# A change to a kernel

A Trainium2 kernel in raw Bass. Each change is traced through the code before it is run; then its result is given, and at the end why.

## The inputs

From the reference program:

~~~python
D_MODEL = 2048
BATCH = 1
SEQ = 256
DEPTH = 1
MLA_HEADS = 8
MLA_NOPE = 128
MLA_ROPE = 64
MLA_V = 128
KV_RANK = 512
ROPE_THETA = 10000.0
MLA_WIDTH = MLA_HEADS * MLA_V
DIFF_HEADS = 8
DIFF_QK = 64
DIFF_V = 2 * DIFF_QK
DIFF_WIDTH = DIFF_HEADS * DIFF_V
Q_BLOCK = 128
EPS = 1e-6
NEG_INF = -1e30
SPLITS = (
    MLA_HEADS * (MLA_NOPE + MLA_ROPE),
    KV_RANK,
    MLA_ROPE,
    DIFF_HEADS * 2 * DIFF_QK,
    DIFF_HEADS * 2 * DIFF_QK,
    DIFF_WIDTH,
    MLA_WIDTH,
    DIFF_WIDTH,
    D_MODEL,
    D_MODEL,
)
IN_WIDTH = sum(SPLITS)
kernel_name = "hybrid_mla_diffattn_gated_block"
_drawn_inputs = setup_inputs
def setup_inputs(seed: int = 0) -> dict:
    key = jax.random.key(seed)
    ks = jax.random.split(key, 20)
    f32 = jnp.float32
    def w(k, shape, fan_in, mult=1.0):
        return jax.random.normal(k, shape, f32) * (mult * fan_in ** -0.5)
    def gain(k, shape):
        return 1.0 + 0.02 * jax.random.normal(k, shape, f32)
    x = jax.random.normal(ks[0], (BATCH, SEQ, D_MODEL), f32)
    c = jax.random.normal(ks[1], (BATCH, D_MODEL), f32)
    positions = jnp.broadcast_to(jnp.arange(SEQ, dtype=jnp.int32)[None, :], (BATCH, SEQ))
    return {
        "x": x,
        "c": c,
        "positions": positions,
        "w_ada": w(ks[2], (DEPTH, D_MODEL, 3 * D_MODEL), D_MODEL, 0.2),
        "b_ada": 0.01 * jax.random.normal(ks[3], (DEPTH, 3 * D_MODEL), f32),
        "g_pre": gain(ks[4], (DEPTH, D_MODEL)),
        "w_in": w(ks[5], (DEPTH, D_MODEL, IN_WIDTH), D_MODEL),
        "g_kv": gain(ks[6], (DEPTH, KV_RANK)),
        "w_ukv": w(ks[7], (DEPTH, KV_RANK, MLA_HEADS * (MLA_NOPE + MLA_V)), KV_RANK),
        "lambda_q1": 0.1 * jax.random.normal(ks[8], (DEPTH, DIFF_QK), f32),
        "lambda_k1": 0.1 * jax.random.normal(ks[9], (DEPTH, DIFF_QK), f32),
        "lambda_q2": 0.1 * jax.random.normal(ks[10], (DEPTH, DIFF_QK), f32),
        "lambda_k2": 0.1 * jax.random.normal(ks[11], (DEPTH, DIFF_QK), f32),
        "g_subln": gain(ks[12], (DEPTH, DIFF_V)),
        "w_o_mla": w(ks[13], (DEPTH, MLA_WIDTH, D_MODEL), MLA_WIDTH),
        "w_o_diff": w(ks[14], (DEPTH, DIFF_WIDTH, D_MODEL), DIFF_WIDTH),
        "w_out": w(ks[15], (DEPTH, D_MODEL, D_MODEL), D_MODEL),
        "g_post": gain(ks[16], (DEPTH, D_MODEL)),
    }
def setup_inputs(seed=0):
    import zlib
    import numpy as np
    out = dict(_drawn_inputs(seed))
    spreads = {}
    factors = {'b_ada': 4.638,
     'g_pre': 8.0,
     'g_kv': 8.0,
     'lambda_q1': 3.606,
     'lambda_k1': 193.784,
     'lambda_q2': 200.0,
     'g_subln': 143.095,
     'g_post': 80.458,
     'lambda_k2': 3.066}
    for name, (base, spread) in spreads.items():
        noise = np.random.default_rng([zlib.crc32(name.encode()), seed]).standard_normal(out[name].shape)
        drawn = base * np.exp(spread * noise) if base else spread * noise
        out[name] = __import__('jax').numpy.asarray(drawn.astype(out[name].dtype))
    for name, factor in factors.items():
        out[name] = (out[name] * factor).astype(out[name].dtype)
    return out
~~~

## The kernel

This version passes the check below. Parts that the changes do not touch are left out, as marked.

~~~python
from contextlib import ExitStack
import math
import concourse.bass as bass
from concourse import mybir
F32 = mybir.dt.float32
F32R = mybir.dt.float32r
BF16 = mybir.dt.bfloat16
I32 = mybir.dt.int32
ALU = mybir.AluOpType
ACT = mybir.ActivationFunctionType
AX_X = mybir.AxisListType.X
P = 128
D = 2048
SEQ = 256
TOK = SEQ // P
KT = D // P
CH = 512
# ... lines 18 to 44 left out
def make_jobs():
    jobs = [("kr", 0), ("gate", 1), ("vd", 0), ("gate", 2), ("vd", 1), ("gate", 3)]
    jobs += [("ukv", i) for i in range(4)]
    jobs += [("qd", 0), ("qd", 1), ("kd", 0), ("kd", 1)]
    for n in range(4):
        jobs += [("mm", n), ("wom", n)]
    for n in range(4):
        jobs += [("md", n), ("wod", n)]
    jobs += [("wout", n) for n in range(4)]
    return jobs
PERIODS = [
    [(("vd", 0), (0,)), 0, (("vd", 1), (0,)), 1, (("gate", 0), (0,)), 2],
    [(("gate", 1), (0, 1)), 0, (("gate", 2), (0, 1)), 1, 2],
    [(("gate", 3), (0, 1, 2)), 0, (("vd", 0), (1, 2)), 1, 2],
    [(("ckv", 0), (0, 1, 2, 3)), 0, (("vd", 1), (1, 2, 3)), 1, 2],
    [(("gate", 0), (1, 2, 3, 4)), 0, (("gate", 1), (2, 3, 4)), 1, 2],
    [(("gate", 2), (2, 3, 4, 5)), 0, (("gate", 3), (3, 4, 5)), 1, 2],
    [(("vd", 0), (3, 4, 5, 6)), 0, (("vd", 1), (4, 5, 6)), 1, 2],
    [(("ckv", 0), (4, 5, 6, 7)), 0, (("gate", 0), (5, 6, 7)), 1, 2],
]
VISITS = [(j, *step) for j, period in enumerate(PERIODS) for step in period if not isinstance(step, int)]
# ... lines 66 to 72 stand in the diff
                 lambda_q1, lambda_k1, lambda_q2, lambda_k2, g_subln,
                 w_o_mla, w_o_diff, w_out, g_post, out):
    pieces = []
    start, end = {}, {}
    visit_end = []
    first_part = []
    for j, period in enumerate(PERIODS):
        first_part.append([])
        for step in period:
            if isinstance(step, int):
                first_part[j].append(len(pieces))
                start.setdefault(step, len(pieces))
                end[step] = len(pieces)
                pieces.append((step, "q", step, j, j == 0, j == KT // 2 - 1))
            else:
                pairs = step[1]
                for i in pairs:
                    first_part[j].append(len(pieces))
                    pieces.append((None, "early", len(visit_end), i, i == pairs[0], i == pairs[-1]))
# ... lines 92 to 94 left out
    for a, (kind, n) in enumerate(make_jobs(), start=3):
# ... lines 96 to 101 left out
    NP = len(pieces)
    first_piece = lambda kind, n: start[acc_of[kind, n]]
    last_piece = lambda kind, n: end[acc_of[kind, n]]
# ... lines 105 to 108 left out
    def piece_source(kind, n, i):
# ... lines 110 to 113 left out
        w, col = {"ukv": (w_ukv, n * CH), "wom": (w_o_mla, n * CH), "wod": (w_o_diff, n * CH),
                  "wout": (w_out, n * CH)}.get(kind) or (w_in, in_cols[kind] + n * CH)
        return w[0, 2 * i * P:2 * (i + 1) * P, col:col + CH].rearrange("(t p) n -> p t n", p=P)
    pe_after = {p: [] for p in range(-1, NP)}
    act_after = {p: [] for p in range(-1, NP)}
    dve_after = {p: [] for p in range(-1, NP)}
    with ExitStack() as ctx:
        KB = 1024
# ... lines 122 to 125 left out
        def sb(name, shape, dt, offset=None):
            size = 4 if dt != BF16 else 2
            for s in shape[1:]:
                size *= s
            if offset is None:
                offset = room((size + 31) // 32 * 32)
            return nc.alloc_sbuf_tensor_at(name, shape, dt, offset=offset)
# ... lines 133 to 135 left out
        room(17 * KB - at[0])
# ... lines 137 to 142 left out
        r_h_hi, r_h_lo, r_o_hi, r_o_lo = room(16 * KB), room(16 * KB), room(16 * KB), room(16 * KB)
        r_a, r_b, r_c = room(32 * KB), room(24 * KB), room(16 * KB)
        h_hi = sb("h_hi", [P, KT, SEQ], F32R, r_h_hi)
        h_lo = sb("h_lo", [P, KT, SEQ], F32R, r_h_lo)
        yg = sb("yg", [P, TOK, D], F32, r_h_hi)
        x_again = sb("x_again", [P, TOK, D], F32, r_h_lo)
        o_hi = sb("o_hi", [P, KT, SEQ], F32R, r_o_hi)
        o_lo = sb("o_lo", [P, KT, SEQ], F32R, r_o_lo)
        xnT = sb("xnT", [P, KT, SEQ], F32, r_o_hi)
        x_tok = sb("x_tok", [P, TOK, D], F32, r_o_lo)
        kr_tok = sb("kr_tok", [P, TOK, ROPE], F32, r_o_hi + 4 * KB)
        kr_dup = sb("kr_dup", [P, TOK, 2 * ROPE], F32, r_o_hi + 5 * KB)
        rot_a = sb("rot_a", [P, HEADS, HALF], F32, r_o_hi + 6 * KB)
        rot_b = sb("rot_b", [P, HEADS, HALF], F32, r_o_hi + 7 * KB)
        ckvT_hi = sb("ckvT_hi", [P, RANK // P, SEQ], F32R, r_o_hi + 8 * KB)
        ckvT_lo = sb("ckvT_lo", [P, RANK // P, SEQ], F32R, r_o_hi + 12 * KB)
        gate_part_sum = sb("gate_part_sum", [P, 4, TOK, CH], F32, r_o_lo)
        qnT = sb("qnT", [P, HEADS, SEQ], F32, r_a)
        qrT = sb("qrT", [P, HEADS // 2, SEQ], F32, r_a + 8 * KB)
        knT = sb("knT", [P, HEADS, SEQ], F32, r_a + 12 * KB)
        v_mla = sb("v_mla", [P, TOK, HEADS, NOPE], F32, r_a + 20 * KB)
        krT_half = sb("krT_half", [P, 2, SEQ], F32, r_a + 30 * KB)
        merged = sb("merged", [P, TOK, D], F32, r_a)
        post_gain = sb("post_gain", [P, D], F32, r_a + 16 * KB)
# ... lines 167 to 173 stand in the diff
        q_tok = sb("q_tok", [P, TOK, HEADS * QH], F32, r_b)
        qr_tok = sb("qr_tok", [P, TOK, HEADS, ROPE], F32, r_b + 12 * KB)
        lam_in = sb("lam_in", [P, 4, DQK], F32, r_b + 20 * KB)
        angle = sb("angle", [P, 5, TOK * HALF], F32, r_b + 22 * KB)
        lam_prod = sb("lam_prod", [P, 2, DQK], F32, r_b + 23 * KB + 256)
        qdT = sb("qdT", [P, HEADS, SEQ], F32, r_b)
        kdT = sb("kdT", [P, HEADS, SEQ], F32, r_b + 8 * KB)
        v_diff = sb("v_diff", [P, TOK, HEADS * P], F32, r_b + 16 * KB)
        ada_rings = [sb("ada_ring", [P, ADA_RING // 2, 2, 2, 2 * P], F32, r_c),
                     sb("ada_ring2", [P, ADA_RING // 2, 2, 2, 2 * P], F32, r_b)]
        silu_gate = sb("silu_gate", [P, 2, TOK, D // 2], F32, r_c)
        bias_gain = sb("bias_gain", [P, 2, CH], F32, r_c + 4 * KB)
        m_hi = sb("m_hi", [P, KT, SEQ], F32R, r_b)
        m_lo = sb("m_lo", [P, KT, SEQ], F32R, r_b + 16 * KB)
        stage = sb("stage", [P, TOK, CH], F32)
        tmp = sb("tmp", [P, CH], F32)
        ada_acc = sb("ada_acc", [P, 2, CH], F32)
        r_p = room(2 * 2 * KEYS * 4 + KEYS * 4 + TOK * P * 4)
        probs = sb("probs", [P, 2, 2, KEYS], F32, r_p)
        probsT = sb("probsT", [P, KEYS], F32, r_p + 4 * KEYS * 4)
        o_gated = sb("o_gated", [P, TOK, P], F32, r_p + 5 * KEYS * 4)
        vd_part = sb("vd_part", [P, 2, TOK, CH], F32, r_p)
# ... lines 196 to 198 left out
        vec_rows = sb("vec_rows", [P, P], F32, r_a)
        ident = sb("ident", [P, P], F32)
# ... lines 201 to 221 left out
        sums = sb("sums", [P, 2, 4], F32)
        recip = sb("recip", [P, 2, 4], F32)
        lam_dot = sb("lam_dot", [P, 2], F32)
        lam_exp = sb("lam_exp", [P, 2], F32)
        lam = sb("lam", [P, 1], F32)
        assert at[0] <= 229368, at[0]
        ps = ctx.enter_context(nc.psum_tensor("ps", [P, 8, CH], F32))
        def sem(name):
            return ctx.enter_context(nc.semaphore(name))
        raw_in = [sem(f"raw_in{i}") for i in range(RING)]
        ada_in = [sem(f"ada_in{i}") for i in range(ADA_RING)]
        gate_in = [sem(f"gate_in{i}") for i in range(2)]
        hi_done, lo_done, piece_used = sem("hi_done"), sem("lo_done"), sem("piece_used")
        x_in = [sem(f"x_in{t}") for t in range(TOK)]
        vec_in, pos_in, pos_row_in, lam_ld = sem("vec_in"), sem("pos_in"), sem("pos_row_in"), sem("lam_ld")
        consts = sem("consts")
        cols_T, cols_ready = sem("cols_T"), sem("cols_ready")
        x_sq, rstd_ready, diag_ready = sem("x_sq"), sem("rstd_ready"), sem("diag_ready")
# ... lines 240 to 247 stand in the diff
        tr_made, tr_copied = sem("tr_made"), sem("tr_copied")
        angles_ready, cossin_ready = sem("angles_ready"), sem("cossin_ready")
        lam_dots, lam_exps = sem("lam_dots"), sem("lam_exps")
        ckv_sq, ckv_scaled, ckv_hi, ckv_lo = sem("ckv_sq"), sem("ckv_scaled"), sem("ckv_hi"), sem("ckv_lo")
        scores_ready, scores_read, max_ready, exps_done = (
            sem("scores_ready"), sem("scores_read"), sem("max_ready"), sem("exps_done"))
        weights_ready = sem("weights_ready")
        pT_made, pT_copied = sem("pT_made"), sem("pT_copied")
        pv_done, head_sq, o_gated_ready = sem("pv_done"), sem("head_sq"), sem("o_gated_ready")
        oT_made, o_hi_ready, o_lo_ready = sem("oT_made"), sem("o_hi_ready"), sem("o_lo_ready")
        sig_ready, merged_ready = sem("sig_ready"), sem("merged_ready")
        mT_made, m_hi_ready, m_lo_ready = sem("mT_made"), sem("m_hi_ready"), sem("m_lo_ready")
        gate_used, gate_acc_ready, gate_summed, gg_ready, bias_in = (
            sem("gate_used"), sem("gate_acc_ready"), sem("gate_summed"), sem("gg_ready"), sem("bias_in"))
        x_again_in, out_ready, out_done = (
            sem("x_again_in"), sem("out_ready"), sem("out_done"))
        y_made = sem("y_made")
        y_squared = [sem(f"y_squared{t}") for t in range(TOK)]
# ... lines 266 to 277 left out
        by_dve = [a for a in range(3, 3 + len(make_jobs())) if pieces[start[a]][1] in ("vd", "gate", "wom", "wod")]
# ... lines 279 to 281 left out
        def wait_acc_read(eng, a):
            if a in by_dve:
                eng.wait_ge(acc_read_dve, by_dve.index(a) + 1)
            elif pieces[start[a]][1] == "wout":
# ... lines 286 to 288 left out
        MLA0 = last_piece("ukv", 0) + 6
# ... lines 290 to 315 left out
        def _(sp):
            for t in range(TOK):
                sp.dma_start(x_tok[:, t, :], x[0, t * P:(t + 1) * P, :]).then_inc(x_in[t], 16)
            def load_ada(j, q):
                n = j * (KT // 2) + q
                if n >= ADA_RING:
                    sp.wait_ge(ada_used, n - ADA_RING + 1)
                for s in range(2):
                    col = s * D + j * 2 * P
                    sp.dma_start(ada_slot(n)[:, :, s, :],
                                 w_ada[0, 2 * q * P:2 * (q + 1) * P, col:col + 2 * P]
                                 .rearrange("(t p) n -> p t n", p=P)).then_inc(ada_in[n % ADA_RING], 16)
            def load_gate(n, i):
                k = n * (KT // 2) + i
                if k >= 2:
                    sp.wait_ge(gate_used, k - 1)
                    sp.wait_ge(gate_used_pool, k - 1)
                else:
                    sp.wait_ge(pv_done, HEADS)
                col = 2 * D + n * CH
                sp.dma_start(gate_ring[:, k % 2, :].rearrange("p (t n) -> p t n", t=2),
                             w_ada[0, 2 * i * P:2 * (i + 1) * P, col:col + CH]
                             .rearrange("(t p) n -> p t n", p=P)).then_inc(gate_in[k % 2], 16)
            def load_bias_gain(n):
                if n == 0:
                    sp.wait_ge(o_gated_ready, HEADS)
                else:
                    sp.wait_ge(gg_ready, n)
                sp.dma_start(bias_gain[:, 0, :], b_ada[0, 2 * D + n * CH:2 * D + (n + 1) * CH]
                             .partition_broadcast(P)).then_inc(bias_in, 16)
                sp.dma_start(bias_gain[:, 1, :], g_post[0, n * CH:(n + 1) * CH]
                             .partition_broadcast(P)).then_inc(bias_in, 16)
            def load_piece(p, kind, n, i):
                if p >= RING:
                    sp.wait_ge(lo_done, p - RING + 1)
                dst = w_raw[:, p % RING, :]
                dst = dst.rearrange("p (t n) -> p t n", n=ROPE if kind == "kr" else CH)
                sp.dma_start(dst, piece_source(kind, n, i)).then_inc(raw_in[p % RING], 16)
            for q in range(KT // 2):
                if q == KT // 2 - 2:
                    load_piece(0, *pieces[0][1:4])
                load_ada(0, q)
            for p, (a, kind, n, i, first, last) in enumerate(pieces):
                for j, q in ada_before.get(p, ()):
                    load_ada(j, q)
                if p >= 1:
                    load_piece(p, kind, n, i)
                if p == 40:
                    with nc.allow_non_contiguous_dma(reason="256 positions, once"):
                        sp.dma_start(pos_q[:, :], positions[0, :].rearrange("(t p) -> p t", p=P)).then_inc(pos_in, 16)
                if p == 41:
                    sp.dma_start(pos_row[:, :], positions[0, :].partition_broadcast(P)).then_inc(pos_row_in, 16)
                if 42 <= p < 46:
                    v = (lambda_q1, lambda_k1, lambda_q2, lambda_k2)[p - 42]
                    sp.dma_start(lam_in[:, p - 42, :], v[0, :].partition_broadcast(P)).then_inc(lam_ld, 16)
                for k in gate_parts_at.get(p + 1, ()):
# ... lines 372 to 381 stand in the diff
            sp.wait_ge(out_done, 16 * len(OUT_PARTS))
        @block.gpsimd
        def _(pool):
            nc.gpsimd.memset(ident[:, :], 0.0).then_inc(pool_step, 1)
            pool.wait_ge(pool_step, 1)
            nc.gpsimd.affine_select(out=ident[:, :], in_=ident[:, :], compare_op=ALU.not_equal, fill=1.0,
                                    base=0, pattern=[[-1, P]], channel_multiplier=1).then_inc(consts, 1)
            nc.gpsimd.memset(power[:, :], -0.5).then_inc(pool_step, 1)
            nc.gpsimd.memset(ones[:, :], 1.0).then_inc(consts, 1)
            nc.gpsimd.memset(half_rows[:, :], 1.0).then_inc(pool_step, 1)
            nc.gpsimd.memset(causal[:, :], 0.0).then_inc(pool_step, 1)
            nc.gpsimd.memset(causal_far[:, :], 0.0).then_inc(pool_step, 1)
            for i, f in enumerate(ROPE_FREQ):
                fill = nc.gpsimd.memset(freq[:, i:i + 1], f)
            fill.then_inc(consts, 1)
            def inverse_root(k, need, count, width):
                pool.wait_ge(need, count)
                nc.gpsimd.tensor_scalar(variance[:, k, :], sumsq[:, k, :], 1.0 / width, EPS,
                                        ALU.mult, ALU.add).then_inc(var_ready, 1)
# ... lines 401 to 403 left out
            for t in range(TOK):
                pool.wait_ge(x_sq, t + 1)
                nc.gpsimd.tensor_scalar(variance[:, R_X, t:t + 1], sumsq[:, R_X, t:t + 1], 1.0 / D, EPS,
                                        ALU.mult, ALU.add).then_inc(x_var, 1)
# ... lines 408 to 422 left out
            def add_odd_rows(ring, cc, fresh, used, count):
                if fresh:
                    nc.gpsimd.tensor_scalar(ada_acc[:, 1, :], ring, cc, None, ALU.mult).then_inc(used, 1)
                else:
# ... lines 427 to 430 left out
                    nc.gpsimd.tensor_tensor(ada_acc[:, 1, :], ada_acc[:, 1, :], ring, ALU.add).then_inc(used, 1)
            inverse_root(R_CKV, ckv_sq, 1, RANK)
            def head_root(h):
# ... lines 434 to 436 left out
                nc.gpsimd.tensor_scalar(variance[:, k, :], sumsq[:, k, :], 1.0 / P, EPS * SQ_SCALE ** 2,
                                        ALU.mult, ALU.add).then_inc(var_ready, 1)
# ... lines 439 to 443 left out
            def odd_gate_rows(k):
                n, i = k // (KT // 2), k % (KT // 2)
                pool.wait_ge(gate_in[k % 2], 16 * (k // 2 + 1))
                if k == 0:
                    pool.wait_ge(ada_turned, KT // 2)
                if i == 0 and n >= 1:
                    pool.wait_ge(gate_summed, n)
                add_odd_rows(gate_ring[:, k % 2, CH:2 * CH], cols[:, V_C + 2 * i + 1:V_C + 2 * i + 2],
# ... lines 452 to 456 left out
            for t in range(TOK):
                pool.wait_ge(y_sums, t + 1)
                nc.gpsimd.tensor_scalar(variance[:, R_Y, t:t + 1], sumsq[:, R_Y, t:t + 1], 1.0 / D, EPS,
                                        ALU.mult, ALU.add).then_inc(var_ready, 1)
# ... lines 461 to 469 left out
        def act_copy_kr(eng):
            eng.wait_ge(tr_made, G_KR + 1)
            for w in range(2):
                ins = act.activation(krT_half[:, w, :], ps[:, group_bank(G_KR), 0:SEQ], ACT.Copy, scale=half_rows[:, w:w + 1])
# ... lines 474 to 484 left out
        def read_q(n):
            def body(eng, b):
                eng.wait_ge(ada_used, (KT // 2) ** 2)
                for t in range(TOK):
                    ins = act.copy(q_tok[:, t, n * CH:(n + 1) * CH], ps[:, b + t, :])
# ... lines 490 to 499 left out
        def act_silu(n):
            def run(eng):
                if n == 0:
                    eng.wait_ge(early_read, len(VISITS))
                    eng.wait_ge(ada_used, (KT // 2) ** 2)
                else:
                    eng.wait_ge(acc_read_dve, dve_reads("gate", n))
                act.activation(silu_gate[:, n // 2, :, n % 2 * CH:(n % 2 + 1) * CH], gate_part_sum[:, n, :, :],
# ... lines 508 to 537 left out
        def read_sigmoid(k):
            def body(eng, b):
                if k == 0:
                    eng.wait_ge(tr_made, N_GROUPS)
                else:
                    eng.wait_ge(acc_read_dve, dve_reads("wom", k - 1) if k <= 4 else dve_reads("wod", k - 5))
# ... lines 544 to 547 left out
        def act_ckv_hi(eng):
            for g in range(2):
                eng.wait_ge(tr_made, G_CKV + g + 1)
                for b in range(2):
                    k = 2 * g + b
                    ins = act.activation(ckvT_hi[:, k, :], ps[:, 4 + (G_CKV + g) % 4, b * SEQ:(b + 1) * SEQ],
                                         ACT.Copy, scale=cols[:, V_GKV + k:V_GKV + k + 1])
# ... lines 555 to 587 left out
        def act_o_hi(m):
            def run(eng):
                eng.wait_ge(oT_made, m + 1)
                scale = 1.0 if m < HEADS else cols[:, NVEC:NVEC + 1]
                act.activation(o_hi[:, m, :], ps[:, 7, SEQ:2 * SEQ], ACT.Copy, scale=scale).then_inc(o_hi_ready, 1)
# ... lines 593 to 598 left out
        def read_y(n):
            def body(eng):
                b = banks(acc_of["wout", n])
                for t in range(TOK):
                    if t == 0:
                        eng.wait_ge(y_made, n + 1)
                    else:
                        eng.wait_ge(piece_used, end[acc_of["wout", n]] + 1)
# ... lines 607 to 610 left out
        act_junk = sb("act_junk", [P, TOK, CH], F32, r_o_hi)
# ... lines 612 to 622 left out
        for v, visit in enumerate(VISITS):
            if visit[1] not in seen:
                seen.add(visit[1])
                act_after[visit_end[v] + 2].append(act_early(v))
        act_after[last_piece("gate", 1) + 4].append(act_silu(0))
        for n in (1, 2, 3):
            act_after[last_piece("gate", n) + 4].append(act_silu(n))
        for n in range(4):
            act_after[last_piece("ukv", n) + 3].append(act_read(acc_of["ukv", n], read_ukv(n)))
        for k, (kind, n) in enumerate((("qd", 0), ("qd", 1), ("kd", 0), ("kd", 1))):
            act_after[last_piece(kind, n) + 3].append(act_read(acc_of[kind, n], read_qk(k)))
        for n in range(4):
            act_after[last_piece("mm", n) + 3].append(act_read(acc_of["mm", n], read_sigmoid(n)))
            act_after[last_piece("md", n) + 3].append(act_read(acc_of["md", n], read_sigmoid(4 + n)))
            act_after[min(last_piece("wout", n) + 3, NP - 1)].append(read_y(n))
# ... lines 638 to 645 left out
        for n in range(4):
            group_at[G_KN + n] = (last_piece("ukv", n) + 2, last_piece("ukv", n) + 6)
        for k, (kind, n) in enumerate((("qd", 0), ("qd", 1), ("kd", 0), ("kd", 1))):
            for g in range(2):
                group_at[G_D + 2 * k + g] = (last_piece(kind, n) + 2 + 2 * g, last_piece(kind, n) + 5 + 2 * g)
# ... lines 651 to 656 left out
            elif g < G_QR:
                if g == G_CKV:
                    act_after[at_act].append(act_ckv_hi)
                continue
            elif g == G_KR:
                act_after[at_act].append(act_copy_kr)
                continue
            elif g < G_D:
                dst = knT[:, 2 * (g - G_KN):2 * (g - G_KN) + 2, :]
            else:
                k = g - G_D
                dst = (qdT if k < 4 else kdT)[:, 2 * (k % 4):2 * (k % 4) + 2, :]
            act_after[at_act].append(act_copy_group(g, dst))
        for h in range(HEADS):
            s, t, v, g = mla_at[h]
            act_after[s + 5].append(act_exps(h))
            act_after[t + 4].append(act_copy_probs(h))
            act_after[g + 4].append(act_o_hi(h))
            s, t, v, g = diff_at[h]
# ... lines 676 to 682 stand in the diff
        def _(eng):
            eng.dma_start(vec_rows[V_C:V_C + KT, :], c[0, :].rearrange("(r n) -> r n", n=P)).then_inc(vec_in, 16)
            for row, n, v in ((V_SHIFT, 2 * KT, b_ada[0, 0:2 * D]), (V_GPRE, KT, g_pre[0, :]),
                              (V_GKV, RANK // P, g_kv[0, :]), (V_GSUB, 1, g_subln[0, :])):
                eng.dma_start(vec_rows[row:row + n, :], v.rearrange("(r n) -> r n", n=P)).then_inc(vec_in, 16)
            for t in range(TOK):
                eng.wait_ge(x_in[t], 16)
                if t:
                    eng.wait_ge(x_sq, t)
                act.activation(sq_junk[:, :], x_tok[:, t, :], ACT.Square, accum_out=sumsq[:, R_X, t:t + 1]).then_inc(x_sq, 1)
            for g in range(KT // 2 - 2):
                eng.wait_ge(xT_made, g + 1)
                t, k = g // 4, g % 4 * 4
                act.copy(xnT[:, k:k + 4, t * P:(t + 1) * P],
                         ps[:, g, :].rearrange("p (k n) -> p k n", k=4)).then_inc(xT_copied, 1)
            eng.wait_ge(gain_base_ready, 1)
# ... lines 699 to 705 stand in the diff
                for k in (2 * j, 2 * j + 1):
                    act.activation(mod_shift[:, k:k + 1], mod_sums[:, k % 2:k % 2 + 1], ACT.Identity,
                                   bias=cols[:, V_SHIFT + k:V_SHIFT + k + 1])
                    ins = act.activation(mod_gain[:, k:k + 1], mod_sums[:, 2 + k % 2:3 + k % 2], ACT.Identity,
                                         scale=cols[:, V_GPRE + k:V_GPRE + k + 1],
                                         bias=cols[:, V_SCALE + k:V_SCALE + k + 1])
                ins.then_inc(mod_ready, 1)
                eng.wait_ge(mod_ready, j + 1)
                for k in (2 * j, 2 * j + 1):
                    ins = act.activation(h_hi[:, k, :], xnT[:, k, :], ACT.Identity, scale=mod_gain[:, k:k + 1],
                                         bias=mod_shift[:, k:k + 1])
                ins.then_inc(h_hi_ready, 1)
                if j == 0:
                    return
                eng.wait_ge(h_lo_ready, j)
                for b in range(2):
                    k = 2 * j + b
                    ins = act.activation(stage[:, 0, b * SEQ:(b + 1) * SEQ], xnT[:, k, :], ACT.Identity,
# ... lines 724 to 743 left out
        def dve_rope(t, src, dst, heads):
            def run(eng):
# ... lines 746 to 754 left out
                link(eng, dve.tensor_tensor(dst[:, :, HALF:ROPE], a, b, ALU.add))
# ... lines 756 to 764 left out
        def join_kr(eng):
# ... lines 766 to 769 left out
            dve.tensor_tensor(kr_tok[:, :, :], kr_tok[:, :, :], parts[:, :, 0, :], ALU.add).then_inc(kr_ready, 1)
        def kr_rope(eng):
# ... lines 772 to 781 left out
            link(eng, dve.tensor_tensor(twice[:, :, :, HALF:ROPE], wide(a), wide(b), ALU.add))
# ... lines 783 to 799 left out
        def mla_max(h):
            def run(eng):
                eng.wait_ge(scores_ready, h + 1)
                diagonal = ps[:, 4, 0:2 * SEQ].rearrange("p (b n) -> p b n", b=2)[:, :, 0:P]
                link(eng, dve.tensor_tensor(diagonal, diagonal, causal[:, :].unsqueeze(1).to_broadcast([P, 2, P]), ALU.add))
# ... lines 805 to 811 left out
        def add_early(v):
            def run(eng):
# ... lines 814 to 820 left out
                dve.tensor_tensor(dst, part_sum(job), ps[:, 6:8, :], ALU.add).then_inc(early_read, 1)
            return run
        def add_late(job):
            def run(eng):
# ... lines 825 to 827 left out
                part = part_sum(job)
                dst = part if job[0] == "gate" else v_diff[:, :, job[1] * CH:(job[1] + 1) * CH]
                dve.tensor_tensor(dst, part, ps[:, banks(a):banks(a) + TOK, :], ALU.add).then_inc(acc_read_dve, 1)
# ... lines 831 to 855 left out
        def diff_scores(h):
            m = HEADS + h
            def run(eng):
# ... lines 859 to 862 left out
                link(eng, dve.scalar_tensor_tensor(
                    out=dst, in0=dist[:, :].unsqueeze(1).to_broadcast([P, 2, KEYS]),
                    scalar=-SLOPES[h] / DIFF_SCALE, in1=ps[:, 4:6, 0:KEYS], op0=ALU.mult, op1=ALU.add))
# ... lines 866 to 889 left out
        def head_squares(h):
            def run(eng):
                eng.wait_ge(pv_done, HEADS + h + 1)
                link(eng, dve.tensor_scalar(tmp[:, 0:SEQ], ps[:, 7, 0:SEQ], SQ_SCALE, SQ_CLAMP, ALU.mult, ALU.min))
                for t in range(TOK):
                    part = tmp[:, t * P:(t + 1) * P]
                    ins = dve.scalar_tensor_tensor(out=tmp[:, SEQ + t * P:SEQ + (t + 1) * P], in0=part, scalar=-SQ_CLAMP,
                                                   in1=part, op0=ALU.max, op1=ALU.mult,
# ... lines 898 to 910 left out
        def merge_mla(n):
            def run(eng):
# ... lines 913 to 915 left out
                for t in range(TOK):
                    ins = dve.tensor_tensor(merged[:, t, n * CH:(n + 1) * CH], ps[:, banks(a) + t, :],
# ... lines 918 to 920 left out
        def merge_diff(n):
            def run(eng):
                a = acc_of["wod", n]
                eng.wait_ge(piece_used, end[a] + 1)
                eng.wait_ge(acc_read_act, by_act.index(acc_of["md", n]) + 1)
                for t in range(TOK):
                    link(eng, dve.tensor_tensor(stage[:, t, :], ps[:, banks(a) + t, :], stage[:, t, :], ALU.mult))
                    part = merged[:, t, n * CH:(n + 1) * CH]
                    link(eng, dve.tensor_tensor(part, part, stage[:, t, :], ALU.add))
                dve.memset(gain_tmp[:, 0:1], 0.0).then_inc(acc_read_dve, 1)
            return run
        def dve_m_lo(n):
            def run(eng):
                eng.wait_ge(m_hi_ready, n + 1)
                dve.tensor_tensor(m_lo[:, 4 * n:4 * n + 4, :].rearrange("p (b k) s -> p b (k s)", b=2), ps[:, 4:6, :],
                                  m_hi[:, 4 * n:4 * n + 4, :].rearrange("p (b k) s -> p b (k s)", b=2).bitcast(F32),
                                  ALU.subtract).then_inc(m_lo_ready, 1)
            return run
        def add_rows(eng, acc, src, cc, fresh, last, signal):
            if fresh:
                ins = dve.tensor_scalar(acc, src, cc, None, ALU.mult)
            else:
                eng.wait_ge(*last)
                ins = dve.scalar_tensor_tensor(out=acc, in0=src, scalar=cc, in1=acc, op0=ALU.mult, op1=ALU.add)
            ins.then_inc(signal, 1)
        def gate_part(k):
            def run(eng):
# ... lines 948 to 951 left out
                if k == 0:
                    eng.wait_ge(ada_turned, KT // 2)
                add_rows(eng, ada_acc[:, 0, :], gate_ring[:, k % 2, 0:CH], cols[:, V_C + 2 * i:V_C + 2 * i + 1], i == 0,
                         (gate_used, k), gate_used)
            return run
        def join_gate(n):
            def run(eng):
                eng.wait_ge(gate_used, (n + 1) * (KT // 2))
                eng.wait_ge(gate_used_pool, (n + 1) * (KT // 2))
                dve.tensor_tensor(ada_acc[:, 0, :], ada_acc[:, 0, :], ada_acc[:, 1, :], ALU.add).then_inc(gate_joined, 1)
            return run
        def gate_finish(n):
            def run(eng):
                eng.wait_ge(gate_summed, n + 1)
                eng.wait_ge(bias_in, 32 * (n + 1))
                link(eng, dve.tensor_tensor(tmp[:, :], ps[:, 6, :], bias_gain[:, 0, :], ALU.add))
                dve.tensor_tensor(post_gain[:, n * CH:(n + 1) * CH], tmp[:, :], bias_gain[:, 1, :],
# ... lines 969 to 971 left out
        def y_gain(n, tiles):
            def run(eng):
                a = acc_of["wout", n]
                eng.wait_ge(gg_ready, n + 1)
                if n == 0:
                    eng.wait_ge(piece_used, last_piece("md", 3) + 1)
                for t in tiles:
                    eng.wait_ge(y_squared[t], n + 1)
                    ins = dve.tensor_tensor(yg[:, t, n * CH:(n + 1) * CH], ps[:, banks(a) + t, :],
                                            post_gain[:, n * CH:(n + 1) * CH], ALU.mult)
                    ins.then_inc(yg_ready, 1)
                    if n == 3:
                        dve.tensor_reduce(sumsq[:, R_Y, t:t + 1], y_sq[:, t, :], AX_X, ALU.add).then_inc(y_sums, 1)
            return run
        seen = set()
        for v, visit in enumerate(VISITS):
            if visit[1] in seen:
                dve_after[visit_end[v] + 2].append(add_early(v))
            seen.add(visit[1])
        for a in by_dve:
            job = pieces[start[a]][1:3]
            if job[0] in ("vd", "gate"):
                dve_after[end[a] + 2].append(add_late(job))
        dve_after[PH1 + 4].append(scale_ckv)
        dve_after[PH1 + 5].append(q_rope(0))
        dve_after[PH1 + 5].append(join_kr)
        dve_after[PH1 + 6].append(q_rope(1))
        dve_after[PH1 + 7].append(kr_rope)
        dve_after[group_at[G_CKV][1]].append(dve_ckv_lo)
        for h in range(HEADS):
            s, t, v, g = mla_at[h]
            dve_after[s + 4].append(mla_max(h))
            dve_after[v + 4].append(mla_out(h))
            dve_after[g + 4].append(dve_o_lo(h))
            s, t, v, g = diff_at[h]
            dve_after[s + 4].append(diff_scores(h))
            dve_after[s + 8].append(diff_weights(h))
            dve_after[v + 4].append(head_squares(h))
            dve_after[v + 5].append(diff_out(h))
            dve_after[g + 4].append(dve_o_lo(HEADS + h))
# ... lines 1012 to 1020 stand in the diff
            for k in parts:
                dve_after[p].append(gate_part(k))
        @block.vector
        def _(eng):
            def ada_part(j, q):
                n = j * (KT // 2) + q
                if q == 0 and j >= 2:
                    eng.wait_ge(ada_turned, j - 1)
                eng.wait_ge(ada_in[n % ADA_RING], 32 * (n // ADA_RING + 1))
                acc = acc_of_group(j)
                for t, done in ((1, ada_odd), (0, ada_used)):
# ... lines 1032 to 1037 stand in the diff
                    for k in range(2):
                        ins = dve.tensor_scalar(stage[:, 0, k * SEQ:(k + 1) * SEQ], xnT[:, k, :], mod_gain[:, k:k + 1],
                                                mod_shift[:, k:k + 1], ALU.mult, ALU.add)
                    ins.then_inc(h_full_ready, 1)
                    eng.wait_ge(h_hi_ready, 1)
                eng.wait_ge(h_full_ready, j + 1)
                dve.tensor_tensor(h_lo[:, 2 * j:2 * j + 2, :].rearrange("p k s -> p (k s)"), stage[:, 0, :],
                                  h_hi[:, 2 * j:2 * j + 2, :].rearrange("p k s -> p (k s)").bitcast(F32),
                                  ALU.subtract).then_inc(h_lo_ready, 1)
            def angles():
                eng.wait_ge(pos_in, 16)
                eng.wait_ge(consts, 3)
                link(eng, dve.tensor_copy(pos_qf[:, :], pos_q[:, :]))
                ang, k_, r_, s_, c_ = (angle[:, i, :] for i in range(5))
                for t in range(TOK):
                    link(eng, dve.tensor_scalar(ang[:, t * HALF:(t + 1) * HALF], freq[:, :], pos_qf[:, t:t + 1], None,
                                                ALU.mult))
                def turns(dst, src, turn):
                    link(eng, dve.tensor_scalar(dst, src, 1.0 / turn, ROUND_MAGIC, ALU.mult, ALU.add))
                    link(eng, dve.tensor_scalar(dst, dst, ROUND_MAGIC, None, ALU.subtract))
                def less(dst, k, part, src):
                    link(eng, dve.scalar_tensor_tensor(out=dst, in0=k, scalar=-part, in1=src, op0=ALU.mult, op1=ALU.add))
# ... lines 1060 to 1063 left out
                link(eng, dve.tensor_tensor(s_, ang, r_, ALU.add))
# ... lines 1065 to 1067 left out
                link(eng, dve.tensor_tensor(ang, ang, r_, ALU.add))
# ... lines 1069 to 1072 left out
                link(eng, dve.tensor_scalar(c_, c_, -1.0, math.pi / 2, ALU.mult, ALU.add))
                dve.memset(gain_tmp[:, 0:1], 0.0).then_inc(angles_ready, 1)
            def mix_products():
# ... lines 1076 to 1078 left out
                dve.tensor_reduce(lam_dot[:, :], lam_prod[:, :, :], AX_X, ALU.add).then_inc(lam_dots, 1)
            def distances():
# ... lines 1081 to 1088 left out
                for lo in (0, SEQ):
                    link(eng, dve.tensor_tensor(dist[:, lo:lo + P], dist[:, lo:lo + P], causal_far[:, :], ALU.add))
            def mix_weight():
                eng.wait_ge(lam_exps, 1)
                link(eng, dve.scalar_tensor_tensor(out=lam[:, :], in0=lam_exp[:, 0:1], scalar=LAMBDA_INIT,
                                                   in1=lam_exp[:, 1:2], op0=ALU.add, op1=ALU.subtract))
            def make_diag(t):
                eng.wait_ge(x_root, t + 1)
                dve.tensor_scalar(x_diag[:, t, :], ident[:, :], rstd[:, R_X, t:t + 1], None, ALU.mult).then_inc(diag_ready, 1)
# ... lines 1098 to 1101 left out
            dve.scalar_tensor_tensor(out=cols[:, V_SCALE:V_SCALE + KT], in0=cols[:, V_SCALE:V_SCALE + KT], scalar=1.0,
                                     in1=cols[:, V_GPRE:V_GPRE + KT], op0=ALU.add,
# ... lines 1104 to 1115 left out
            for p, (a, kind, n, i, first, last) in enumerate(pieces):
                for j, q in ada_before.get(p, ()):
                    ada_part(j, q)
                eng.wait_ge(hi_done, p + 1)
                if kind == "kr":
                    dve.tensor_tensor(kr_half(p, 1), kr_raw_piece(p), kr_half(p, 0).bitcast(F32),
                                      ALU.subtract).then_inc(lo_done, 1)
                else:
                    dve.tensor_tensor(w_lo[:, p % RING, :], w_raw[:, p % RING, :],
                                      w_hi[:, p % RING, :].bitcast(F32), ALU.subtract).then_inc(lo_done, 1)
                if p in h_after:
                    make_h_lo(h_after[p])
                if p == PH1 - 6:
                    angles()
                if p == PH1 - 3:
                    mix_products()
                if p == mla_at[1][0]:
                    distances()
                if p == mla_at[3][0]:
# ... lines 1135 to 1141 stand in the diff
                eng.wait_ge(y_root, t + 1)
                for tile, part in OUT_PARTS:
                    if tile == t:
                        dve.scalar_tensor_tensor(out=yg[:, t, part], in0=yg[:, t, part], scalar=rstd[:, R_Y, t:t + 1],
                                                 in1=x_again[:, t, part], op0=ALU.mult,
                                                 op1=ALU.add).then_inc(out_ready, 1)
        @block.tensor
        def _(pe):
# ... lines 1150 to 1165 stand in the diff
                if g == G_QN:
                    pe.wait_ge(acc_read_act, 3)
                    pe.wait_ge(early_read, len(VISITS))
                if g == G_QN + 3:
                    pe.wait_ge(kr_ready, 1)
                if g == G_QR:
                    pe.wait_ge(lo_done, PH1 + 7 + 1)
                if g == G_CKV:
                    pe.wait_ge(ckv_scaled, 1)
                if g == G_KR:
                    pe.wait_ge(lo_done, PH1 + 8 + 1)
                if G_KN <= g < G_D:
                    pe.wait_ge(acc_read_act, by_act.index(acc_of["ukv", g - G_KN]) + 1)
                if g >= G_D:
                    kind, n = (("qd", 0), ("qd", 1), ("kd", 0), ("kd", 1))[(g - G_D) // 2]
                    pe.wait_ge(acc_read_act, by_act.index(acc_of[kind, n]) + 1)
                if g >= 4:
                    pe.wait_ge(tr_copied, g - 3 if g < G_KN else g)
                for b in range(2):
                    if g == G_KR and b:
                        break
                    for t in range(TOK):
# ... lines 1188 to 1203 left out
                        ins = tr(ps[:, bank, b * SEQ + t * P:b * SEQ + (t + 1) * P], src, ident[:, :])
                ins.then_inc(tr_made, 1)
            def mla_scores(h):
# ... lines 1207 to 1209 left out
                for t, (lo, keys) in enumerate(((0, P), (P, SEQ))):
                    q = slice(t * P, (t + 1) * P)
                    mm(ps[:, 4, lo:lo + keys], lhsT=qnT[:, h, q], rhs=knT[:, h, 0:keys], start=t == 0, stop=False,
                       skip_group_check=True)
                for t, (lo, keys) in enumerate(((0, P), (P, SEQ))):
                    q = slice(t * P, (t + 1) * P)
# ... lines 1216 to 1228 left out
            def transpose_probs(m):
# ... lines 1230 to 1238 left out
                for k in range(3):
                    ins = tr(ps[:, 6, k * P:(k + 1) * P], probs[:, m % 2, 0, k * P:(k + 1) * P], ident[:, :])
# ... lines 1241 to 1253 left out
            def transpose_out(m):
# ... lines 1255 to 1257 left out
                for t in range(TOK):
                    ins = tr(ps[:, 7, SEQ + t * P:SEQ + (t + 1) * P], o_gated[:, t, :], ident[:, :])
                ins.then_inc(oT_made, 1)
            def transpose_merged(n):
                pe.wait_ge(acc_read_dve, dve_reads("wod", n))
                if n >= 1:
                    pe.wait_ge(m_lo_ready, n)
                for b in range(4):
                    for t in range(TOK):
                        ins = tr(ps[:, 4 + b // 2, b % 2 * SEQ + t * P:b % 2 * SEQ + (t + 1) * P],
                                 merged[:, t, n * CH + b * P:n * CH + (b + 1) * P], ident[:, :])
# ... lines 1269 to 1275 left out
            def turn_kr():
                pe.wait_ge(acc_read_act, by_act.index(acc_of["kr", 0]) + 1)
                pe.wait_ge(early_read, len(VISITS))
                for t in range(TOK):
                    ins = tr(ps[:, 7, t * P:(t + 1) * P], kr_raw[:, t * P:(t + 1) * P], ident[:, :])
# ... lines 1281 to 1290 left out
            for n in range(4):
                pe_after[merge_at[n]].append(lambda n=n: transpose_merged(n))
# ... lines 1293 to 1295 left out
            tr(ps[:, 7, 0:NVEC], vec_rows[0:NVEC, :], ident[0:NVEC, 0:NVEC]).then_inc(cols_T, 1)
# ... lines 1297 to 1310 left out
            for p, (a, kind, n, i, first, last) in enumerate(pieces[:NP - LAST_GROUP]):
# ... lines 1312 to 1319 left out
                if kind == "early" and first:
                    pe.wait_ge(ada_read, sums_until(p))
# ... lines 1322 to 1327 left out
                if kind == "wod" and n == 0 and first:
                    pe.wait_ge(o_lo_ready, 2 * HEADS)
                if kind == "wout" and n == 0:
# ... lines 1331 to 1335 left out
                wide, tiles = CH, 2
                s_hi, s_lo = {"ukv": (ckvT_hi, ckvT_lo), "wom": (o_hi, o_lo), "wod": (o_hi, o_lo),
                              "wout": (m_hi, m_lo)}.get(kind, (h_hi, h_lo))
# ... lines 1339 to 1346 left out
                if kind == "wout" and last:
                    order.sort(key=lambda rt: rt[1])
                for r, t in order:
                    k = 2 * i + r + (HEADS if kind == "wod" else 0)
# ... lines 1351 to 1353 left out
                    q = slice(t * P, (t + 1) * P)
# ... lines 1355 to 1359 left out
                    if kind == "wout" and last and (r, t) == (tiles - 1, 0):
# ... lines 1361 to 1366 left out
            for t in range(TOK):
                q = slice(t * P, (t + 1) * P)
                for p in tail:
                    pe.wait_ge(lo_done, p + 1)
                    for r in range(2):
                        k = 2 * pieces[p][3] + r
                        hi, lo = (w[:, p % RING, r * CH:(r + 1) * CH] for w in (w_hi, w_lo))
# ... lines 1374 to 1399 left out
~~~

## The check

Each version is built for the chip and then run in the instruction-level simulator with its race detector on. The run must end, and the outputs must be finite and agree with the reference within bounds. A version can fail by a data race, a semaphore race, a deadlock, NaN or inf, wrong values, a read of memory that it has not written, or a refusal by the build. The simulator fills memory that was never written with NaN and refuses most reads of bytes that still belong to an earlier tile.

## Change 1, to the kernel above

~~~diff
--- before.py
+++ after.py
@@ -66,7 +66,7 @@
 EARLY_PAIRS = {}
 for _, job, pairs in VISITS:
     EARLY_PAIRS[job] = EARLY_PAIRS.get(job, 0) + len(pairs)
-OUT_PARTS = [(t, part) for t in range(TOK) for part in (slice(0, D // 4), slice(D // 4, D // 2), slice(D // 2, D))]
+OUT_PARTS = [(t, part) for t in range(TOK) for part in [slice(c, c + CH) for c in range(0, D, CH)]]
 LAST_GROUP = 3
 PIECES_OF = {"kr": 1, "ukv": 2, "wom": 4, "wod": 4}
 def hybrid_block(nc, x, c, positions, w_ada, b_ada, g_pre, w_in, g_kv, w_ukv,
@@ -167,7 +167,7 @@
         ckv_part = sb("ckv_part", [P, TOK, CH], F32, r_a + 24 * KB)
         x_diag = sb("x_diag", [P, TOK, P], F32, r_a + KB)
         sq_junk = sb("sq_junk", [P, D], F32, r_a + 8 * KB)
-        sum_junk = sb("sum_junk", [P, 4, TOK, P], F32, r_a + 16 * KB)
+        sum_junk = sb("sum_junk", [P, 4, P], F32, r_a + 16 * KB)
         ada_acc2 = sb("ada_acc2", [P, 2, CH], F32, r_a + 4 * KB)
         kr_raw = sb("kr_raw", [P, SEQ], F32, r_a + 29 * KB)
         gate_ring = sb("gate_ring", [P, 2, PIECE], F32, r_a + 24 * KB)
@@ -240,8 +240,8 @@
         var_ready = sem("var_ready")
         xT_made, xT_copied = sem("xT_made"), sem("xT_copied")
         x_var, x_root = sem("x_var"), sem("x_root")
-        ada_used, ada_turned, ada_read, mod_ready = (
-            sem("ada_used"), sem("ada_turned"), sem("ada_read"), sem("mod_ready"))
+        ada_used, ada_joined, ada_turned, ada_read, mod_ready = (
+            sem("ada_used"), sem("ada_joined"), sem("ada_turned"), sem("ada_read"), sem("mod_ready"))
         gain_base_ready = sem("gain_base_ready")
         h_full_ready, h_hi_ready, h_lo_ready = sem("h_full_ready"), sem("h_hi_ready"), sem("h_lo_ready")
         acc_read_act, acc_read_dve = sem("acc_read_act"), sem("acc_read_dve")
@@ -372,10 +372,11 @@
                     load_gate(k // (KT // 2), k % (KT // 2))
                     if k % (KT // 2) == 4:
                         load_bias_gain(k // (KT // 2))
-                if kind == "wout" and n == 0 and i == 0:
+                if kind == "wout" and n >= 1 and i % 2 == 0 and n < 3:
+                    part = (n - 1) * 4 + i // 2
+                    t, half = part // 4, slice(part % 4 * CH, (part % 4 + 1) * CH)
                     sp.wait_ge(piece_used, last_piece("md", 3) + 1)
-                    for t in range(TOK):
-                        sp.dma_start(x_again[:, t, :], x[0, t * P:(t + 1) * P, :]).then_inc(x_again_in, 16)
+                    sp.dma_start(x_again[:, t, half], x[0, t * P:(t + 1) * P, half]).then_inc(x_again_in, 16)
             for k, (t, part) in enumerate(OUT_PARTS):
                 sp.wait_ge(out_ready, k + 1)
                 sp.dma_start(out[0, t * P:(t + 1) * P, part], yg[:, t, part]).then_inc(out_done, 16)
@@ -676,7 +677,7 @@
             act_after[s + 6].append(act_exps(HEADS + h))
             act_after[t + 4].append(act_copy_probs(HEADS + h))
             act_after[g + 4].append(act_o_hi(HEADS + h))
-        merge_at = [last_piece("wod", n) + 5 for n in range(4)]
+        merge_at = [last_piece("wod", n) + 3 + (n == 3) for n in range(4)]
         for n in range(4):
             act_after[merge_at[n] + 4].append(act_m_hi(n))
         @block.scalar
@@ -699,7 +700,7 @@
             def make_h(j):
                 eng.wait_ge(ada_turned, j + 1)
                 for b in range(4):
-                    ins = act.activation(sum_junk[:, b, :, :], ps[:, 6:8, b * P:(b + 1) * P], ACT.Copy,
+                    ins = act.activation(sum_junk[:, b, :], ps[:, 6, b * P:(b + 1) * P], ACT.Copy,
                                          accum_out=mod_sums[:, b:b + 1])
                 ins.then_inc(ada_read, 1)
                 eng.wait_ge(ada_read, j + 1)
@@ -1012,9 +1013,10 @@
         for n in range(4):
             dve_after[last_piece("wom", n) + 3].append(merge_mla(n))
             dve_after[last_piece("wod", n) + 3].append(merge_diff(n))
-            dve_after[merge_at[n] + 4].append(dve_m_lo(n))
             dve_after[gate_end[n] + 1].append(join_gate(n))
             dve_after[gate_sum_at[n] + 4].append(gate_finish(n))
+        for n in range(4):
+            dve_after[merge_at[n] + 4].append(dve_m_lo(n))
         for n in range(3):
             dve_after[min(last_piece("wout", n) + 3, NP - 1)].append(y_gain(n, range(TOK)))
         for p, parts in gate_parts_at.items():
@@ -1032,6 +1034,9 @@
                     row = ada_slot(n)[:, t, :, :].rearrange("p s n -> p (s n)")
                     cc = cols[:, V_C + 2 * q + t:V_C + 2 * q + t + 1]
                     add_rows(eng, acc[:, t, :], row, cc, q == 0, (done, n), done)
+                if q == KT // 2 - 1:
+                    eng.wait_ge(ada_used, n + 1)
+                    dve.tensor_tensor(acc[:, 0, :], acc[:, 0, :], acc[:, 1, :], ALU.add).then_inc(ada_joined, 1)
             def make_h_lo(j):
                 if j == 0:
                     eng.wait_ge(mod_ready, 1)
@@ -1135,7 +1140,7 @@
                     mix_weight()
                 for work in dve_after[p]:
                     work(eng)
-            eng.wait_ge(x_again_in, 16 * TOK)
+            eng.wait_ge(x_again_in, 16 * 8)
             for t in range(TOK):
                 y_gain(3, [t])(eng)
                 eng.wait_ge(yg_ready, 3 * TOK + t + 1)
@@ -1150,16 +1155,15 @@
             mm = nc.tensor.matmul
             tr = nc.tensor.transpose
             def turn_ada(j):
-                pe.wait_ge(ada_used, (j + 1) * (KT // 2))
+                pe.wait_ge(ada_joined, j + 1)
                 if j:
                     pe.wait_ge(ada_read, j)
                     visits = sum(end < place for end in visit_end for place, k in sum_before.items() if k == j)
                     if visits:
                         pe.wait_ge(early_read, visits)
                 acc = acc_of_group(j)
-                for t in range(2):
-                    for b in range(4):
-                        ins = tr(ps[:, 6 + t, b * P:(b + 1) * P], acc[:, t, b * P:(b + 1) * P], ident[:, :])
+                for b in range(4):
+                    ins = tr(ps[:, 6, b * P:(b + 1) * P], acc[:, 0, b * P:(b + 1) * P], ident[:, :])
                 ins.then_inc(ada_turned, 1)
             def group(g):
                 bank = group_bank(g)
~~~

### Trace

1. The diff, hunk by hunk.
- `OUT_PARTS`: three slices per token tile become four of 512 columns, so 8 entries.
- `sum_junk`: [P,4,TOK,P] becomes [P,4,P] at `r_a + 16 KB`.
- New semaphore `ada_joined`.
- SP: `x_again` arrives in eight 512-column pieces during `wout` n = 1, 2.
- `merge_at`: +5 becomes +3, or +4 for n = 3.
- `make_h`: sums PSUM bank 6 only.
- `dve_m_lo` is appended after all `gate_finish` entries.
- `ada_part`: a DVE add joins the acc halves at q = 7.
- Final DVE wait: 16*TOK becomes 16*8.
- `turn_ada`: waits `ada_joined`, transposes four blocks of `acc[:, 0]` into bank 6.

2. Output parts. `range(0, 2048, 512)` gives columns 0, 512, 1024, 1536, for t = 0 then t = 1. DVE raises `out_ready` once per entry in list order, 1 to 8, while SP waits k + 1 for k = 0..7 and finally 16*8 = 128 on `out_done`. The slices cover every column, and both sides read the same list.

3. Are all bytes of `x_again` loaded? A `wout` job spans K = 2048, 256 rows per piece, so i runs 0..7. For n = 1, i = 0,2,4,6 gives parts 0..3: t = 0, quarters 0..3. For n = 2 the parts are 4..7: t = 1, quarters 0..3. Eight DMAs of 16 make 128, the value DVE awaits. Several are in flight on one semaphore, which would be unsafe for an intermediate value, but only the full total is awaited. The names `t`, `half` and `part` are not captured by `load_piece`.

4. `x_again` lies over `h_lo`. Is that free? The block waits `piece_used >= last_piece("md", 3) + 1`, and `md` is the last job kind that takes the default operands `(h_hi, h_lo)`. PE gets there without needing a later SP load, since SP has already issued pieces past that point. No cycle forms.

5. Join arithmetic. For group j, n = 8j + q. Each `ada_part` runs odd rows (signal `ada_odd`) and then even rows (signal `ada_used`). At j = 0, q = 7 the new wait is `ada_used >= 8`; at j = 7 it is 64. The last even add raises exactly those values, so the wait ends by itself.

6. Is `acc[:, 1]` complete when the join reads it? Its last writer raises `ada_odd`, which is not awaited. The Trainium skill says under VectorE that DRAIN does not make a same-engine read-after-write safe, and that a semaphore or one intervening DVE op removes the hazard. Here the odd write is followed by the even add, and the join waits on that later add's completion. The skill's PSUM page calls the VectorE queue strict FIFO. The earlier PE reader of both halves likewise relied on `ada_used` alone. The even half is covered directly by `eng.wait_ge(ada_used, n + 1)`.

7. Reuse of acc. `acc_of_group` is not printed; two buffers exist, and the guard begins at j >= 2. Group 2 waits `ada_turned >= 1`, which follows turn 0, which waited `ada_joined >= 1`. The last group's join precedes turn 7, and both Pool's `odd_gate_rows(0)` and DVE's `gate_part(0)` wait `ada_turned >= 8` before writing `ada_acc`. The WAR pairs are ordered.

8. Could the new PE wait block? PE formerly waited for `ada_used` = 8(j+1) at the same place; the join is the next DVE instruction after that increment and depends on nothing else. Ring slots are still released by `ada_used`, and the join does not read the ring.

9. Values. Ring columns are shift blocks b = 0,1 and scale blocks b = 2,3. Each transpose puts `acc[:, 0, b*128:...]` turned into bank 6, and the activation sums 128 columns into `mod_sums[:, b]`. Formerly that sum ran over both halves; now the halves are added first. Only fp32 rounding order differs. The output `sum_junk[:, b, :]` and the input are both [128,128], legal for ScalarE.

10. Bank 7 is no longer written by `turn_ada`. Does an early piece lose an ordering it inherited? Early pieces wait `ada_read`, and visits still end with `early_read`, which covers banks 6:8. PE still passes `turn_ada(0)` first, and its wait now comes from a later DVE instruction. Copies of x groups 6 and 7 are in omitted lines; ACT's printed loop takes only groups 0..5.

11. Merge timing, n = 0..2. Let L be the last `wod` piece. `transpose_merged(n)` sits after PE piece L+3 and waits for `merge_diff(n)`, which sits in `dve_after[L+3]`. Can DVE reach it? PE running piece L+3 already needed that piece's hi and lo, so DVE has done its subtraction. `merge_diff` needs `piece_used` L+1, already issued on PE, and ACT's `md` read, placed at (L-4)+3 = L-1. Nothing there waits for PE beyond L+3.

12. Then ACT's `act_m_hi(n)` and `dve_m_lo(n)` sit at L+7, before the next `md` read at L+11. PE's next transposes, at L+15, wait `m_lo_ready`, so banks 4:6 are not overwritten early. The attention users of banks 4 and 5 ended before `wod` 0, by `pe.wait_ge(o_lo_ready, 2 * HEADS)`; that also frees `qdT`, `kdT` and `v_diff` under `m_hi` and `m_lo`.

13. n = 3: transposes follow L+4, `m_hi`/`m_lo` come at L+8. Slices k = 12..15 are first needed by `wout` i = 6, piece L+7. ACT must reach L+8 while PE stands at L+7, formerly L+9. The ring demand is thus smaller than in the passing version. The `wout` n = 0 waits are not printed, but the signals' counts and order are unchanged.

14. Memory under `m_lo`. It starts at `r_b + 16 KB`; `r_b` is 24 KB, so `m_lo(3)` (offset 12..16 KB) covers `r_c + 4..8 KB`, exactly `bias_gain`. Is `gate_finish(3)` still earlier? `gate_sum_at` is not printed. In the old lists `dve_m_lo(3)` at L+9 preceded a `gate_finish(3)` in the same slot, so a correct old order implies `gate_finish(3)` at L+8 or earlier. The new slot is L+8, and the separate later loop puts `dve_m_lo` behind it there. The one-step shift for n = 3 and the append order close that tie. PE's gate sum uses bank 6, disjoint from 4:6.

15. Balance. Nothing found is certain or probable to fail. The riskiest access is `m_lo(3)` over `bias_gain`, closed by appending `dve_m_lo` after `gate_finish` with `+ (n == 3)`; the next is the join's read of `acc[:, 1]`, closed by `eng.wait_ge(ada_used, n + 1)`. The forecast is a pass, with remaining doubt on the unprinted `gate_sum_at` and `wout` waits.

Verdict before the run: it passes the check (chance of passing: 87 in 100).

### Result

The version passed the check. It also gave the right result on a Trainium2 chip.

## Why change 1 passed

A near version read memory that it had not written, or went out of bounds:

~~~text
RuntimeError: Attempt to read data for sbuf tensor bias_gain_94 (id: 51) accessed memory that's potentially conflicting with
  - m_lo_96 (line 132, 
~~~

From that version to this one:

~~~diff
--- before.py
+++ after.py
@@ -678,5 +678,5 @@
             act_after[t + 4].append(act_copy_probs(HEADS + h))
             act_after[g + 4].append(act_o_hi(HEADS + h))
-        merge_at = [last_piece("wod", n) + 3 for n in range(4)]
+        merge_at = [last_piece("wod", n) + 3 + (n == 3) for n in range(4)]
         for n in range(4):
             act_after[merge_at[n] + 4].append(act_m_hi(n))
@@ -1014,7 +1014,8 @@
             dve_after[last_piece("wom", n) + 3].append(merge_mla(n))
             dve_after[last_piece("wod", n) + 3].append(merge_diff(n))
-            dve_after[merge_at[n] + 4].append(dve_m_lo(n))
             dve_after[gate_end[n] + 1].append(join_gate(n))
             dve_after[gate_sum_at[n] + 4].append(gate_finish(n))
+        for n in range(4):
+            dve_after[merge_at[n] + 4].append(dve_m_lo(n))
         for n in range(3):
             dve_after[min(last_piece("wout", n) + 3, NP - 1)].append(y_gain(n, range(TOK)))
~~~

The easiest place to break is the memory under `m_lo`. It starts at `r_b + 16 KB` and is 16 KB per partition, so `dve_m_lo(3)` (k = 12..15) writes `r_b + 28..32 KB`. `r_b` is 24 KB long, so that is `r_c + 4..8 KB`, all of `bias_gain`. `gate_finish(3)` must read `bias_gain` first. Their order on the DVE queue decides which comes first, and `gate_finish` itself waits for its reads (`dve_step`, `gg_ready`) before the next entry runs.

Let L be the last `wod` piece of n = 3. Before the change `dve_m_lo(3)` stood in `dve_after[L+9]`. The near version used `last_piece("wod", n) + 3`, which moved it to L+7, and appended it ahead of `gate_finish(n)`. Its read of `bias_gain` then met bytes owned by `m_lo`. The message names both tensors, and `m_lo(3)` is the only slice of `m_lo` that covers `bias_gain`, so the early write is `dve_m_lo(3)`.

This version puts it at L+8 by `+ (n == 3)` and appends every `dve_m_lo` in a later loop. Both versions together place `gate_finish(3)` at L+7 or L+8: at either slot it now runs first, at L+8 only because of the append order.

The rule, from code and message: bytes that two buffers share may be written under one name only after the last read of the data they hold under the other. The VectorE queue being strict FIFO, from the Trainium skill's PSUM page, list order decides which comes first; the waits on `dve_step` and `gg_ready` in `gate_finish` then cover its reads before `dve_m_lo(3)` writes.

The trace in hindsight. The forecast was right. Step 14 decided it: it found the exact overlap of `m_lo(3)` with `bias_gain` and named both protections. One number is off on recount: step 12 puts PE's next transposes at L+15, which holds for n = 0 and 1; after n = 2 they stand at L+16, because `merge_at[3]` is one later. The conclusion of that step is unchanged.

Step 14 bounded `gate_finish(3)` at L+8 from the earlier version's order, because `gate_sum_at` is not printed. The near run now supplies the lower bound L+7 and confirms the danger. Steps 7, 10 and 13 also leaned on left-out lines: `acc_of_group`, the copies of x groups 6 and 7, and the `wout` n = 0 waits. The pass settles these for the simulator, and the chip run gave the right result.

To carry over. When a change moves a write in a per-piece work list, compute the bytes that write covers under every overlaid name. Then check that the last reader of those bytes, if it is on the same engine, stands earlier on the queue, including the append order inside a shared slot, and that a wait or an explicit drain covers it; if it is on another engine, check that a wait covers it.
